# A change to a kernel

A Trainium2 kernel in raw Bass. Each change is traced through the code before it is run; then its result is given, and at the end why.

## The inputs

From the reference program:

~~~python
D_MODEL = 1024
BATCH = 1
SEQ = 512
DEPTH = 1
CHUNK = 64
CONV_CH = D_MODEL
CONV_WIDTH = 31
SG_WIDTH = D_MODEL
SG_HEADS = 8
SG_HEAD_DIM = SG_WIDTH // SG_HEADS
SG_BLOCK = 128
N_GROUPS = 4
EXPERTS_PER_GROUP = 8
N_EXPERTS = N_GROUPS * EXPERTS_PER_GROUP
TOP_K = 2
D_EXPERT = D_MODEL // 2
EXPERT_BLOCK = 256
IN_COLS = 2 * CONV_CH + 2 * SG_WIDTH + 2 * D_MODEL
EPS = 1e-6
N_HEADS_A = 8
HEAD_DIM_A = 64
N_IDX_HEADS = 16
IDX_DIM = 64
TOPK_MAX = 256
N_HEADS_B = 8
QK_NOPE_DIM = 64
QK_ROPE_DIM = 32
V_DIM_B = 64
Q_LORA = 384
KV_LORA = 256
D_MIX = N_HEADS_A * HEAD_DIM_A + N_HEADS_B * V_DIM_B
D_FF = 2816
ROPE_THETA = 10000.0
Q_BLOCK = 128
PROJ_SIZES = (
    N_HEADS_A * HEAD_DIM_A,
    HEAD_DIM_A,
    HEAD_DIM_A,
    N_IDX_HEADS * IDX_DIM,
    IDX_DIM,
    N_IDX_HEADS,
    Q_LORA,
    KV_LORA,
    QK_ROPE_DIM,
)
D_PROJ = sum(PROJ_SIZES)
_drawn_inputs = setup_inputs
def setup_inputs(seed=0):
    out = dict(first_inputs(seed))
    for name, value in second_inputs(seed + 1).items():
        if name != "x":
            out[name + "_2"] = value
    return out
def setup_inputs(seed=0):
    import zlib
    import numpy as np
    out = dict(_drawn_inputs(seed))
    spreads = {}
    factors = {'conv_ln_g': 2.897,
     'sg_ln_g': 3.708,
     'sg_ln_b': 3.307,
     'b_sg': 4.55,
     'b_router_group': 3.818,
     'b_router_expert': 4.312,
     'g_q_lat_2': 5.801,
     'g_kv_lat_2': 3.269,
     'g_ffn2_2': 3.158}
    for name, (base, spread) in spreads.items():
        noise = np.random.default_rng([zlib.crc32(name.encode()), seed]).standard_normal(out[name].shape)
        drawn = base * np.exp(spread * noise) if base else spread * noise
        out[name] = __import__('jax').numpy.asarray(drawn.astype(out[name].dtype))
    for name, factor in factors.items():
        out[name] = (out[name] * factor).astype(out[name].dtype)
    return out
~~~

## The kernel

This version passes the check below. Parts that the changes do not touch are left out, as marked.

~~~python
from contextlib import ExitStack
import numpy as np
import concourse.bass as bass
from concourse import mybir
P = 128
T = 512
TT = T // P
D = 1024
KT = D // P
EPS = 1e-6
CONV_W = 31
PAD = CONV_W - 1
# ... lines 13 to 16 left out
GROUPS, PER_GROUP = 4, 8
EXPERTS = GROUPS * PER_GROUP
D_EXP = 512
TOP = 2
CAP, CAP_BITS = 64, 6
PASSES = (TOP * T) // CAP + EXPERTS
FF = 2816
FT = FF // P
HALF = D // 2
# ... lines 26 to 38 left out
WSLOTS = 3
# ... lines 40 to 45 left out
AX = mybir.AxisListType
# ... lines 47 to 59 left out
K_ID, K_ONE, K_UP, K_RA, K_RB = 0, 128, 256, 384, 512
# ... lines 61 to 91 left out
        return np.arange(T, dtype=np.float32)[None, :] * inv.astype(np.float32)[:, None]
# ... lines 93 to 102 left out
def program(nc, A, out):
    with ExitStack() as ctx:
        def sb(name, n, dt=F32):
            return ctx.enter_context(nc.sbuf_tensor(name, [P, n], dt))
        def sem(name):
            return ctx.enter_context(nc.semaphore(name))
# ... lines 109 to 114 left out
        e_int = sb("expert_of_pass", 2 * PASSES, I32)
        mix_gain = sb("mix_gain", 8)
        g_cur = [sb(f"gather_now{b}", 1, I32) for b in range(2)]
# ... lines 118 to 120 left out
        gather_row = sb("gather_row", PASSES + 4, I32)
# ... lines 122 to 140 left out
        ident, ones = const[:, K_ID:K_ID + P], const[:, K_ONE:K_ONE + P]
        at = {}
# ... lines 143 to 165 left out
        with ExitStack() as c1:
            hhi_ = c1.enter_context(nc.sbuf_tensor("h_hi", [P, KT * T], F32R))
            hlo_ = c1.enter_context(nc.sbuf_tensor("h_lo", [P, KT * T], F32R))
            with nc.sbuf_tensor("arena1", [P, AR + 112], F32) as ar1:
# ... lines 170 to 206 left out
        mix_rows = ar1[:, 1280:1408]
# ... lines 208 to 219 left out
        xg = [ar1[:, 24576 + b * 512:24576 + b * 512 + 512] for b in range(2)]
        y_tok = hx_[:, :].rearrange("p (t j d) -> p t j d", t=TT, j=TOP)
# ... lines 222 to 227 left out
        psum = ctx.enter_context(nc.psum_tensor("psum", [P, 8, T], F32))
        def bank(g, m):
            return psum[:, 4 * (g % 2) + m, :]
        consts_in = sem("consts_in")
# ... lines 232 to 237 left out
        w_hi = sem("w_hi_ready")
        w_lo = sem("w_lo_ready")
# ... lines 240 to 246 stand in the diff
        wsg_t = sem("w_sg_transposed")
        wsg_r = sem("w_sg_ready")
# ... lines 249 to 271 left out
        sq_r = sem("square_ready")
# ... lines 273 to 292 left out
        def square(eng, src, gain=1.0):
            if cnt["sq_act"] >= 2:
                eng.wait_ge(sq_u, cnt["sq_act"] - 1)
            eng.activation(sq[:, cnt["sq_act"] % 2, :], src, ACT.Square, scale=gain).then_inc(sq_r, 1)
# ... lines 297 to 301 left out
        def sum_squares(eng, b, n=KT):
            for k in range(n):
                eng.wait_ge(sq_r, cnt["sq_pe"] + 1)
                eng.matmul(psum[:, b, :], ones, sq[:, cnt["sq_pe"] % 2, :], start=(k == 0),
# ... lines 306 to 356 left out
        def on_diagonal(eng, scales, n):
            eng.tensor_tensor(diag.rearrange("p (t q) -> p t q", q=P), ident.unsqueeze(1).to_broadcast([P, TT, P]),
                              scales.unsqueeze(2).to_broadcast([P, TT, P]), ALU.mult).then_inc(diag_r, 1)
# ... lines 360 to 364 left out
        def spread(eng, n, bt):
            eng.wait_ge(diag_r, SPREAD_AT[n])
            eng.matmul(psum[:, bt, :], ones, diag, start=True, stop=True).then_inc(bc_r, 1)
# ... lines 368 to 407 left out
        def mul_chunk(eng, c0, k, g, kts, xh, xl, first, last, i=0, step=0, ms=range(4)):
# ... lines 409 to 421 left out
        def mul_groups(eng, c0, g0, n, xh, xl):
# ... lines 423 to 425 left out
            lo = 1 if g0 < 2 else 0
# ... lines 427 to 451 left out
        def sp_vectors(sp):
# ... lines 453 to 457 left out
            sp.dma_start(tap_rows[0:CONV_W, :], A["conv_w"][0]).then_inc(vec_in, 16)
        def sp_block1(sp):
            sp.dma_start(const[:, 0:K_UP], A["consts"][:, 0:K_UP]).then_inc(consts_in, 16)
            for t in range(TT):
                sp.dma_start(x_tok[:, t, :], A["x"][0, t * P:(t + 1) * P, :]).then_inc(x_in[t], 16)
# ... lines 463 to 474 left out
            sp.dma_start(wsg_in, A["w_sg"].rearrange("o h q k -> q (o h) k")).then_inc(sg_in, 16)
# ... lines 476 to 478 left out
            sp.dma_start(const[:, K_UP:K_N], A["consts"][:, K_UP:K_N]).then_inc(tables_in, 16)
# ... lines 480 to 482 left out
            with nc.allow_non_contiguous_dma(reason="gains in the order of the gathered rows"):
                for h in range(2):
                    sp.dma_start(row_gain[:, :].rearrange("p (c h) -> p h c", h=2)[:, h, :],
                                 A["norm_ffn_g"].rearrange("o (h p c) -> (o h) p c", h=2, c=4)[h]).then_inc(tables_in, 16)
# ... lines 487 to 490 left out
            for c in range(18, 48):
                load_in(c)
                if c in (20, 24, 28, 32):
                    r = c - 20
                    sp.wait_ge(pad_r, 3)
                    sp.dma_start(y_dram.rearrange("(p r) d -> p r d", p=P)[:, r:r + 4, :],
                                 junk[:, :].unsqueeze(1).to_broadcast([P, 4, HALF])).then_inc(moe["prepared"], 16)
            for c0, name in ((C_SGO, "w_sg_out"), (C_CVO, "w_conv_out"), (C_WO, "w_out")):
                wv = A[name].rearrange("o (k p) n -> p (o k) n", p=P)
# ... lines 500 to 517 left out
        def mul_rows(eng, c, g, kts, xh, xl, first, last):
# ... lines 519 to 521 left out
            for a, t in tiles_:
                f = slice(t * P, t * P + P)
                o, kt, end = bank(g, t), kts[a], last and a == CK - 1
                eng.matmul(o, xh[kt][:, f], whi[:, s, a, :], start=(first and a == 0), stop=False)
                eng.matmul(o, xl[kt][:, f], whi[:, s, a, :], start=False, stop=False)
                mm = eng.matmul(o, xh[kt][:, f], wlo[:, s, a, :], start=False, stop=end)
                if end and t < TT - 1:
# ... lines 529 to 536 stand in the diff
                if t == 0:
                    pe.wait_ge(vec_r, 1)
                for k in range(KT):
# ... lines 540 to 559 left out
            def sum_spatial():
                pe.wait_ge(wsg_r, 2)
                for q in range(2):
                    mm = pe.matmul(psum[:, 2 + q, :], ones, wsgT[:, 4 * q:4 * q + 4, :].rearrange("p h q -> p (h q)"),
# ... lines 564 to 670 left out
        def act_block1(act):
# ... lines 672 to 718 left out
            def mix_high(ks):
                for k in ks:
# ... lines 721 to 724 left out
                act.activation(conv[:, k, :], psum[:, k, :], ACT.Silu, bias=col("conv_ln_b", k),
                               scale=col("conv_ln_g", k)).then_inc(c_r, 1)
# ... lines 727 to 733 stand in the diff
                act.activation(stat(X_INV, t), stat(X_SQ, t), ACT.Sqrt, bias=eps_col, scale=1.0 / D).then_inc(rroot_r, 1)
                act.wait_ge(rinv_r, t + 1)
# ... lines 736 to 963 left out
        moe = {n: sem("moe_" + n) for n in (
            "h_tok", "h_dram", "scale", "exp_in", "exp", "onehot", "rank", "pos", "table",
# ... lines 966 to 968 left out
        w_gu = [sem(f"moe_gate_up_in{b}") for b in range(WSLOTS)]
# ... lines 970 to 972 left out
        idx_r = sem("moe_index_ready")
        wr_in = sem("router_in")
        h_dram = nc.dram_tensor("normed_rows", (2 * T, HALF), F32, kind="Internal").ap()
        y_dram = nc.dram_tensor("expert_rows", (2 * TOP * T, HALF), F32, kind="Internal").ap()
        SC = [0]
        def scratch(*dims):
            n = int(np.prod(dims))
            o = SC[0]
            SC[0] += n
            assert SC[0] <= 2560
            t = raw_[:, o:o + n]
            if len(dims) == 2:
                t = t.rearrange("p (a b) -> p a b", b=dims[1])
            if len(dims) == 3:
                t = t.rearrange("p (a b c) -> p a b c", b=dims[1], c=dims[2])
            return t
        lg = scratch(TT, NR)
        g_max, g_sel, g_w, v1, v2, i1, i2, den = (scratch(TT, 1) for _ in range(8))
        token_scale = scratch(TT, 1)
        g_tmp, g_hot = scratch(TT, GROUPS), scratch(TT, GROUPS)
        e_all = scratch(TT, GROUPS, PER_GROUP)
        es, e_tmp, e_hot = scratch(TT, PER_GROUP), scratch(TT, PER_GROUP), scratch(TT, PER_GROUP)
        ex = scratch(TT, GROUPS + 1)
        hot = [scratch(TT, EXPERTS) for _ in range(TOP)]
        hots, place = scratch(TT, EXPERTS), scratch(TT, EXPERTS)
        w_tok = [scratch(TT, 1) for _ in range(TOP)]
        pos_f = scratch(TT, TOP)
# ... lines 1000 to 1010 stand in the diff
        def iota(n):
            return const[:, K_IOTA:K_IOTA + n]
        def last_pair(eng):
            return eng.value_load(sched[0:1, S_LAST:S_LAST + 1], min_val=EXPERTS - 3, max_val=PASSES - 3) + 1
        def expert_rows(name, e, k):
            src = A[name].rearrange("o e (h p k) n -> (o e) p h k n", p=P, k=k)
            return src[e] if isinstance(e, int) else src[bass.ds(e, 1)].rearrange("o p h k n -> p (o h) k n")
        def load_gate_up(sp, e, b):
            for h, landed in enumerate((w_gu, w_gu2)):
                for w, name in enumerate(("w_expert_gate", "w_expert_up")):
                    src = A[name].rearrange("o e (h p k) n -> (o e) h p k n", p=P, k=KT // 2)
                    src = src[e, h] if isinstance(e, int) else src[bass.ds(e, 1), h].rearrange("o p k n -> p (o k) n")
# ... lines 1023 to 1026 left out
        def sp_router(sp):
            wv = A["w_router_group"].rearrange("o (k p) e -> p (o k) e", p=P)
            we = A["w_router_expert"].rearrange("o (k p) e -> p (o k) e", p=P)
            with nc.allow_non_contiguous_dma(reason="router weights"):
                sp.dma_start(wr[:, :, 0:GROUPS], wv).then_inc(wr_in, 16)
                sp.dma_start(wr[:, :, GROUPS:NR], we).then_inc(wr_in, 16)
                sp.dma_start(br[:, 0:GROUPS], A["b_router_group"].to_broadcast([P, GROUPS])).then_inc(wr_in, 16)
                sp.dma_start(br[:, GROUPS:NR], A["b_router_expert"].to_broadcast([P, EXPERTS])).then_inc(wr_in, 16)
        def sp_moe(sp):
# ... lines 1036 to 1043 left out
            for t in range(TT):
                sp.wait_ge(moe["h_tok"], t + 1)
                sp.dma_start(h_dram[2 * P * t:2 * P * (t + 1), :].rearrange("(p h) d -> p (h d)", h=2),
                             h_tok[:, t, :]).then_inc(moe["h_dram"], 16)
            sp.wait_ge(moe["h_dram"], 16 * TT)
            load_gate_up(sp, 2, 2)
            sp.wait_ge(moe["tables"], 2)
            sp.dma_start(junk[:, :], A["consts"][:, K_I2:K_ALL]).then_inc(moe["prepared"], 16)
# ... lines 1052 to 1057 left out
            with sp.Fori(1, EXPERTS // WSLOTS) as i:
                for b in range(WSLOTS):
                    reload(i * WSLOTS + b, b, sched[0:1, bass.ds(S_END + WSLOTS * i - WSLOTS + b, 1)])
            for e in range(EXPERTS // WSLOTS * WSLOTS, EXPERTS):
# ... lines 1062 to 1065 left out
            sp.dma_start(sq_[:, :], A["norm_final_g"].rearrange("(o d) -> o d", o=1).to_broadcast([P, D])).then_inc(tables_in, 16)
        def load_rows(sp, t):
            sp.dma_start(y_tok[:, t, :, :].rearrange("p j d -> p (j d)"),
                         y_dram[2 * TOP * P * t:2 * TOP * P * (t + 1), :].rearrange(
                             "(p r) d -> p (r d)", r=2 * TOP)).then_inc(y_in[t], 16)
# ... lines 1071 to 1083 left out
        def pe_moe(pe):
# ... lines 1085 to 1108 left out
            def turn(n, b):
                pe.wait_ge(gathered[b], 16 * (n // 2 + 1) if isinstance(n, int) else n * 8 + (16 - 8 * b))
                if not isinstance(n, int) or n >= 2:
                    pe.wait_ge(moe["x"], n - 1)
                for c in range(4):
                    mm = pe.transpose(psum[:, b, c * P:(c + 1) * P], xg[b].rearrange("p (i c) -> p c i", c=4)[:, c, :], ident)
                mm.then_inc(moe["x_t"], 1)
            def gate_up(n, b, w, halfway, turns):
                for k in range(KT):
                    if k == KT // 2:
                        if halfway is not None:
                            halfway()
                        pe.wait_ge(w_gu2[w], turns * 32 + 32)
                    for q in range(2):
                        mm = pe.matmul(psum[q * CAP:(q + 1) * CAP, 2 + b, :].rearrange("p (w n) -> p w n", w=2),
                                       xgT[b][:, k % 4, (k // 4) * CAP:(k // 4 + 1) * CAP],
                                       wgu[w][:, :, k, q * 256:(q + 1) * 256], start=(k == 0), stop=(k == KT - 1))
                mm.then_inc(moe["gu"], 1)
            def down(n, b, w):
                for k in range(4):
                    for q in range(2):
                        mm = pe.matmul(psum[q * CAP:(q + 1) * CAP, 6 + b, :],
                                       heT[b][:, k % 2, (k // 2) * CAP:(k // 2 + 1) * CAP],
                                       wd[w][:, k, q * T:(q + 1) * T], start=(k == 0), stop=(k == 3))
                mm.then_inc(moe["pass"], 1)
            def turns_of(n):
                return pe.value_load(sched[0:1, n:n + 1] if isinstance(n, int) else sched[0:1, bass.ds(S_TURN + n, 1)],
                                     min_val=0, max_val=EXPERTS // WSLOTS)
            def slot_of(n):
                return pe.value_load(sched[0:1, S_SLOT + n:S_SLOT + n + 1] if isinstance(n, int)
                                     else sched[0:1, bass.ds(S_SLOT + n, 1)], min_val=0, max_val=WSLOTS - 1)
            def first_half(n, b, halfway):
                turns, slot = turns_of(n), slot_of(n)
                def gate_up_of(w):
                    pe.wait_ge(w_gu[w], turns * 32 + 32)
                    gate_up(n, b, w, halfway, turns)
                pe.wait_ge(moe["x"], n + 1)
                with pe.If(slot < 1):
                    gate_up_of(0)
                with pe.Else():
                    with pe.If(slot < 2):
                        gate_up_of(1)
                    with pe.Else():
                        gate_up_of(2)
# ... lines 1153 to 1158 left out
            def second_half(n, b):
# ... lines 1160 to 1164 left out
                if not isinstance(n, int) or n >= 2:
# ... lines 1166 to 1173 left out
            def two(i):
                for b in range(2):
                    n = 2 * i + b
                    first_half(n + 1, 1 - b, lambda: turn_h(n, b))
                    turn(n + 2, b)
                    second_half(n, b)
            pe.sem_inc(moe["pass"], 1)
# ... lines 1181 to 1189 stand in the diff
                with pe.If(i * 2 + 2 < total):
                    two(i)
            n = last_pair(pe)
            hold_clock(pe, 5, 9)
            first_half(n + 1, 1, lambda: turn_h(n, 0))
# ... lines 1195 to 1198 left out
            for t in range(TT):
                for b in range(2):
                    pe.wait_ge(moe["y"], n + 1 + max(b, int(t == 1)))
                    for q in range(2):
                        half = slice(q * CAP, q * CAP + CAP)
# ... lines 1204 to 1206 left out
        def act_moe(act):
# ... lines 1208 to 1223 left out
            def pass2(n, b):
                act.wait_ge(moe["gu"], n + 2)
                if not isinstance(n, int) or n >= 2:
# ... lines 1227 to 1234 left out
            total = act.value_load(sched[0:1, S_END + EXPERTS - 1:S_END + EXPERTS], min_val=EXPERTS, max_val=PASSES)
# ... lines 1236 to 1239 left out
        def dve_moe(dve):
            dve.wait_ge(tables_in, 48)
            dve.tensor_tensor(both_gains, gain_of("norm_final_g"), gain_of("g_ffn1_2"), ALU.mult).then_inc(gain_r, 1)
            dve.wait_ge(w_lo, C_WO + 8)
# ... lines 1244 to 1251 stand in the diff
                dve.wait_ge(rows_t, 3 * KT + k + 1)
                dve.wait_ge(lg_u, k - 3)
# ... lines 1254 to 1259 left out
            def bc(t, n):
                return t.to_broadcast([P, TT, n])
            def counts(n):
                return iota(n).unsqueeze(1).to_broadcast([P, TT, n])
            def link(ins):
                dlink(dve, ins)
            def first_max(vals, n, best, where, one_hot, tmp):
                link(dve.tensor_reduce(best, vals, AX.X, ALU.max))
                link(dve.tensor_tensor(tmp, vals, bc(best, n), ALU.is_equal))
                link(dve.scalar_tensor_tensor(out=tmp, in0=tmp, scalar=-AWAY, in1=counts(n), op0=ALU.mult, op1=ALU.add))
                link(dve.tensor_reduce(where, tmp, AX.X, ALU.min))
                link(dve.tensor_tensor(one_hot, tmp, bc(where, n), ALU.is_equal))
# ... lines 1272 to 1274 left out
            link(dve.tensor_tensor(lg, lg, br.unsqueeze(1).to_broadcast([P, TT, NR]), ALU.add))
            gl = lg[:, :, 0:GROUPS]
            first_max(gl, GROUPS, g_max, g_sel, g_hot, g_tmp)
            link(dve.tensor_tensor(e_all, lg[:, :, GROUPS:NR].rearrange("p t (g j) -> p t g j", g=GROUPS),
                                   g_hot.unsqueeze(3).to_broadcast([P, TT, GROUPS, PER_GROUP]), ALU.mult))
            link(dve.tensor_reduce(es, e_all.rearrange("p t g j -> p t j g"), AX.X, ALU.add))
# ... lines 1281 to 1283 left out
            for j, i_ in enumerate((i1, i2)):
                link(dve.scalar_tensor_tensor(out=i_, in0=g_sel, scalar=float(PER_GROUP), in1=i_, op0=ALU.mult,
                                              op1=ALU.add))
                link(dve.tensor_tensor(hot[j], ids.unsqueeze(1).to_broadcast([P, TT, EXPERTS]), bc(i_, EXPERTS),
                                       ALU.is_equal))
# ... lines 1289 to 1292 left out
            link(dve.tensor_reduce(g_w, ex[:, :, 0:GROUPS], AX.X, ALU.add))
            link(dve.tensor_scalar(den, ex[:, :, GROUPS:GROUPS + 1], 1.0, None, ALU.add))
            link(dve.tensor_tensor(den, den, g_w, ALU.mult))
            link(dve.reciprocal(w_tok[0], den))
# ... lines 1297 to 1308 stand in the diff
                link(dve.tensor_tensor(hot[j], hot[j], place, ALU.mult))
                link(dve.tensor_reduce(pos_f[:, :, j:j + 1], hot[j], AX.X, ALU.add))
            link(dve.tensor_copy(pos, pos_f))
# ... lines 1312 to 1324 stand in the diff
                ins = dve.tensor_tensor(
                    held[:, :, 1, :].rearrange("p (t j) n -> p t j n", j=TOP)[:, :, j, :],
# ... lines 1327 to 1335 stand in the diff
            link(dve.tensor_scalar(scatter_row[:, :], slots[:, 0, :], BIG, None, ALU.add))
            link(dve.tensor_scalar(e_int[:, 0:NPS], scatter_row[:, :], 1, None, ALU.arith_shift_right))
# ... lines 1338 to 1343 stand in the diff
            link(dve.tensor_scalar(sched[:, S_TURN:S_TURN + PASSES], e_int[:, 0:PASSES], 5, None, ALU.arith_shift_right))
            link(dve.scalar_tensor_tensor(out=sched[:, S_SLOT:S_SLOT + PASSES], in0=sched[:, S_TURN:S_TURN + PASSES],
                                          scalar=-float(WSLOTS), in1=e_of, op0=ALU.mult, op1=ALU.add))
            link(dve.memset(sched[:, S_TURN + PASSES:S_TURN + PASSES + 1], (EXPERTS - 1) // WSLOTS))
            link(dve.memset(sched[:, S_SLOT + PASSES:S_SLOT + PASSES + 1], (EXPERTS - 1) % WSLOTS))
            link(dve.tensor_scalar(e_int[:, 0:1], p_end[:, EXPERTS - 1:EXPERTS], -3.0, None, ALU.add))
            link(dve.tensor_scalar(sched[:, S_LAST:S_LAST + 1], e_int[:, 0:1], 1, None, ALU.bitwise_or))
            dve.tensor_copy(sched[:, S_END:S_END + EXPERTS], p_end).then_inc(moe["tables"], 1)
            dve.wait_ge(moe["tables"], 2)
            gain_bc = row_gain[:, :].rearrange("p (c h) -> p c h", h=2).unsqueeze(3).to_broadcast([P, 4, 2, CAP])
# ... lines 1354 to 1364 left out
            def weighted(n, b):
                dve.wait_ge(moe["pass"], n + 2)
                if not isinstance(n, int) or n >= 2:
                    dve.wait_ge(scattered[b], (n - b) * 8)
                w = row_weight[:, n:n + 1] if isinstance(n, int) else row_weight[:, bass.ds(n, 1)]
# ... lines 1370 to 1380 left out
            total = dve.value_load(sched[0:1, S_END + EXPERTS - 1:S_END + EXPERTS], min_val=EXPERTS, max_val=PASSES)
# ... lines 1382 to 1389 left out
            dve.sem_inc(moe["drained"], 1)
# ... lines 1391 to 1396 left out
            dve.sem_inc(moe["drained"], 1)
# ... lines 1398 to 1409 left out
        def pool_moe(pool):
            pool.wait_ge(lg_u, KT)
            pool.memset(ar1[:, 24576:25600], 0.0).then_inc(idx_r, 1)
            pool.wait_ge(moe["tables"], 1)
            pool.wait_ge(moe["h_dram"], 16 * TT)
# ... lines 1415 to 1426 stand in the diff
                if not isinstance(n, int) or n >= 2:
                    pool.wait_ge(scattered[b], (n - b) * 8)
                pool.tensor_copy(s_cur[b][:, :], s).then_inc(idx_r, 1)
                pool.wait_ge(idx_r, 2 * n + 6)
                pool.wait_ge(moe["y"], n + 1)
                pool.sem_inc(moe["begun"], 1)
# ... lines 1433 to 1438 stand in the diff
            pool.wait_ge(moe["tables"], 2)
            def two(i):
# ... lines 1441 to 1444 left out
            total = pool.value_load(sched[0:1, S_END + EXPERTS - 1:S_END + EXPERTS], min_val=EXPERTS, max_val=PASSES)
# ... lines 1446 to 1452 left out
            pool.sem_inc(moe["done"], 1)
            pool.wait_ge(moe["prepared"], 80)
            for b in range(2):
                pool.tensor_copy(token_col[:, b:b + 1], gather_row[:, bass.ds(n + b, 1)]).then_inc(idx_r, 1)
                pool.wait_ge(idx_r, 2 * n + 5 + 2 * b)
                pool.sem_inc(moe["begun"], 1)
                pool.tensor_scalar(hot_of[b], junk[:, :], const[:, K_HALF:K_HALF + 1], token_col[:, b:b + 1], ALU.add,
                                   ALU.is_equal).then_inc(idx_r, 1)
            pool.wait_ge(idx_r, 2 * n + 8)
            pool.sem_inc(moe["hot"], 2)
# ... lines 1463 to 1469 left out
        over_root = stat_std[:, :].unsqueeze(1).to_broadcast([P, 2, T])
        def sp_ffn(sp, j):
            gate = A[f"w{j + 1}_gate_2"].rearrange("o (k p) n -> p (o k) n", p=P)
            up = A[f"w{j + 1}_up_2"].rearrange("o (k p) n -> p (o k) n", p=P)
            down = A[f"w{j + 1}_down_2"].rearrange("o (k p) n -> p (o k) n", p=P)
            H = CN // 2
            def load_group(g, i=0, ks=range(4)):
                c = (g + 2 * i) * H
                cols = slice(c, c + H) if isinstance(c, int) else bass.ds(c, H)
                for k in ks:
                    load_chunk(sp, C_UP[j] + 4 * g + k + 8 * i, (C_UP[j] + k) % RAW, gate[:, 2 * k:2 * k + 2, cols],
                               up[:, 2 * k:2 * k + 2, cols])
            if j == 0:
                sp.wait_ge(moe["drained"], 1)
                load_group(0, ks=(0,))
                sp.wait_ge(moe["drained"], 2)
                load_group(0, ks=(1,))
                sp.wait_ge(moe["spread"], TT)
                load_group(0, ks=(2, 3))
# ... lines 1489 to 1493 left out
            if j:
                sp.dma_start(sq_[:, :], A["g_final_2"].rearrange("(o d) -> o d", o=1).to_broadcast([P, D])).then_inc(
# ... lines 1496 to 1653 left out
            if j == 0:
                split_lo(dve, C_MIX, 0, n=NARROW)
                residual_rows(dve, 1, 1, C_DN[0] + 2 * N_UP, 0.5)
# ... lines 1657 to 1663 stand in the diff
        qa = tiles(ar3[:, 0:2048])
        mixb = tiles(ar3[:, 2048:6144])
        KK, KV, CKV, CQ = 1, 2, 3, 5
# ... lines 1667 to 1683 left out
        best = stat_mean[:, 0:24].rearrange("p (b e) -> p b e", e=8)
        ropes = [(mixb[:, KK, :], "A"), (mixb[:, KV, :], "B")]
        ropes += [(qi[:, k, :], "A") for k in range(8)] + [(qa[:, k, :], "A") for k in range(4)]
        R_KV, R_QI, R_QA = 2, 2, 10
        rot_of = {"A": const[:, K_RA:K_RA + P], "B": const[:, K_RB:K_RB + P]}
        cos_of = {"A": const[:, K_CA:K_CA + T], "B": const[:, K_CBT:K_CBT + T]}
        sin_of = {"A": const[:, K_SA:K_SA + T], "B": const[:, K_SB:K_SB + T]}
# ... lines 1691 to 1703 left out
        lat_sq = [sq[:, 0, :], sq[:, 1, :]] + [cosb[:, k, :] for k in range(3)]
# ... lines 1705 to 1716 left out
        units += [("A", h, b) for b in range(TT) for h in range(HA)]
# ... lines 1718 to 1725 left out
        ROUNDS = TOPK // 8
        AMONG, STEPS, AHEAD, BEHIND = (15, 16, 17, 18, 19), 6, 38, 70
        def sp_mix(sp):
# ... lines 1729 to 1761 left out
            for g in range(2):
                for k in range(4):
                    load_chunk(sp, C_MO + 4 * g + k, (C_MO + k) % RAW,
                               wo[:, 2 * MO_K[k]:2 * MO_K[k] + 2, CN * g:CN * g + CN])
                    if g == 1 and k == 1:
                        sp.wait_ge(w_used, C_MIX + 20)
                        sp.dma_start(q_turn, A["consts"][:, K_Q:K_Q + P]).then_inc(mx["q_in"], 16)
                        sp.dma_start(after_groups[:, 1024:2048], A["consts"][:, K_Q + P:K_I2]).then_inc(mx["q_in"], 16)
# ... lines 1770 to 1808 left out
        def weigh(pe, u):
            kind, h, b = units[u]
            if kind == "A" and b == 0:
                pe.wait_ge(mx["lo"], h // 2 + 1)
# ... lines 1813 to 1822 left out
        def pe_mix(pe):
# ... lines 1824 to 1834 left out
            def index_pair(p):
# ... lines 1836 to 1842 left out
                for j in range(2):
                    rows = slice(64 * j, 64 * j + 64)
# ... lines 1845 to 1856 stand in the diff
                    pe.wait_ge(diag_r, LATENTS_AT + n)
                    pe.matmul(psum[:, 1 + n, :], ones, lat_diag[n], start=True, stop=True).then_inc(bc_r, 1)
# ... lines 1859 to 1928 left out
            for half in range(2):
                group_read(pe, G_MO + half - 2)
                for k in range(4):
                    if half == 0:
                        pe.wait_ge(mx["lo"], (4, 4, 6, 8)[k])
# ... lines 1934 to 1938 left out
        def act_mix(act):
# ... lines 1940 to 1952 left out
            def rows_of_kv():
# ... lines 1954 to 1956 left out
                act.activation(wi_tok, kv_ps[:, :, HQ:HQ + HI], ACT.Copy, scale=float(HI * 64) ** -0.5).then_inc(
# ... lines 1958 to 1965 left out
            def square_latents():
                group_read(act, G_MIX + 3)
                act.wait_ge(mx["rope"], R_QA)
                for k in range(5):
                    act.activation(lat_sq[k], mixb[:, (CQ + k) if k < 3 else (CKV + k - 3), :], ACT.Square).then_inc(sq_r, 1)
# ... lines 1971 to 2018 left out
            def high(n):
                act.wait_ge(at_["out"], part_done[n])
                act.activation(ohi[:, out_tile(n), :], psum[:, 4 + n % 4, :], ACT.Copy).then_inc(mx["hi"], 1)
# ... lines 2022 to 2035 left out
        def dve_mix(dve):
            dsts = [ar3[:, 2560:4096], ar3[:, 18688:20736], ar3[:, 20736:22784], ar3[:, 4096:6144], ar3[:, 0:2048]]
            def read_group(g):
                dve.wait_ge(w_used, C_MIX + 4 * g + 4)
                b, n = 4 * ((G_MIX + g) % 2), 4 if g else NARROW // P
                dve.tensor_tensor(tiles(dsts[g]), psum[:, b:b + n, :],
                                  stat_std[:, :].unsqueeze(1).to_broadcast([P, n, T]), ALU.mult).then_inc(
# ... lines 2043 to 2069 left out
            def sines_of_queries():
                for r in range(R_QA, len(ropes)):
                    dve.wait_ge(mx["rot"], r + 1)
                    dve.tensor_tensor(sine_of_query[r - R_QA], psum[:, rot_bank[r], :], sin_of["A"], ALU.mult).then_inc(
# ... lines 2074 to 2080 left out
            def accumulate(q):
                if q == 0:
                    dve.wait_ge(mx["kv_tok"], 2)
                for j in range(2):
                    for i, b in enumerate((3, 2, 1)):
# ... lines 2086 to 2098 left out
            def choose(i):
                r, b = i // 6, i % 3 + 1
                if i % 6 < 3:
                    if r:
                        dve.wait_ge(mx["marked"], 3 * r - 3 + b)
                    dve.max(best[:, b - 1, :], sc[b]).then_inc(mx["best"], 1)
                    return
                dve.wait_ge(mx["best"], 3 * r + b)
                dve.match_replace(sc[b], best[:, b - 1, :], sc[b], MARK).then_inc(mx["marked"], 1)
                if r == ROUNDS - 1:
                    dve.wait_ge(mx["marked"], 3 * r + b)
# ... lines 2110 to 2116 left out
            def invert_latents():
                dve.wait_ge(std_r, 2)
                dlink(dve, dve.reciprocal(small[:, LAT:LAT + 2 * TT], small[:, LAT:LAT + 2 * TT]))
                for n in range(2):
                    dve.tensor_tensor(lat_diag[n].rearrange("p (t q) -> p t q", q=P),
                                      ident.unsqueeze(1).to_broadcast([P, TT, P]),
                                      stat(LAT + TT * n).unsqueeze(2).to_broadcast([P, TT, P]), ALU.mult).then_inc(diag_r, 1)
            def latents():
                group_read(dve, G_MIX + 3)
                for n, (name, first, k_n) in enumerate((("g_q_lat_2", CQ, 3), ("g_kv_lat_2", CKV, 2))):
                    dve.wait_ge(bc_r, LATENTS_AT + n)
                    for k in range(k_n):
                        dve.scalar_tensor_tensor(out=mixb[:, first + k, :], in0=mixb[:, first + k, :], scalar=col(name, k),
                                                 in1=psum[:, 1 + n, :], op0=ALU.mult, op1=ALU.mult).then_inc(mx["lat"], 1)
            for c in range(3, 20):
# ... lines 2132 to 2142 left out
                if c == 12:
                    rope(range(6, 10))
                for q in idx_after.get(c, ()):
# ... lines 2146 to 2157 stand in the diff
            for r in range(2):
                dve.wait_ge(mx["q_rot"], r + 1)
                dve.tensor_tensor(q_pr[:, r, :], psum[:, 6 + r, :], q_sin, ALU.mult).then_inc(mx["q_rot_read"], 1)
# ... lines 2161 to 2164 left out
            def softmax_in(u):
                kind, h, b = units[u]
                S = P * (b + 1)
                if kind == "B":
                    bias, scale = const[:, K_CB + 384 - P * b:K_CB + 512], float(HQ) ** -0.5
                else:
                    bias, scale = triangle if b == 0 else sc[b], float(HDA) ** -0.5
# ... lines 2172 to 2179 left out
            def low(n):
                dve.wait_ge(mx["hi"], n + 1)
                dve.tensor_tensor(olo_k[out_tile(n)], psum[:, 4 + n % 4, :], ohi[:, out_tile(n), :].bitcast(F32),
                                  ALU.subtract).then_inc(mx["lo"], 1)
# ... lines 2184 to 2190 left out
            late = 6 * ROUNDS - BEHIND - 6
            for u in range(len(units) + 3):
# ... lines 2193 to 2198 left out
                choose_to(BEHIND + 6 + late * min(u + 1, NB) // NB)
# ... lines 2200 to 2212 left out
        def pool_mix(pool):
            pool.wait_ge(tables_in, 48)
            pool.wait_ge(w_used, C_MIX)
            for r in range(R_QA):
                group_read(pool, G_MIX + rot_group[r])
# ... lines 2218 to 2223 stand in the diff
            pool.wait_ge(mx["k_pe"], HB)
            for r in range(R_QA, len(ropes)):
# ... lines 2226 to 2329 left out
~~~

## The check

Each version is built for the chip and then run in the instruction-level simulator with its race detector on. The run must end, and the outputs must be finite and agree with the reference within bounds. A version can fail by a data race, a semaphore race, a deadlock, NaN or inf, wrong values, a read of memory that it has not written, or a refusal by the build. The simulator fills memory that was never written with NaN and refuses most reads of bytes that still belong to an earlier tile. The race detector takes semaphore waits and drains, with what follows from them, as order. Queue order serves between TensorE's matmuls and transposes, except in the row-tile case below; on another engine it does not order a compute instruction's write after an earlier compute instruction's read, whatever the distance. It also counts as data races, when nothing orders them, two engines on one PSUM bank and 32-partition quadrant, reads included; two matmuls from different row tiles of one tiling mode into one bank and quadrant; and two Pool instructions in which different Q7 cores both read or both write the same 16 partitions, the cores being counted from each operand's start partition. A wait on an engine's compute instruction covers its earlier compute instructions. Most reads of SBUF or PSUM bytes last written under another tensor's name are refused, padding included.

## Change 1, to the kernel above

~~~diff
--- before.py
+++ after.py
@@ -240,7 +240,6 @@
         w_used = sem("w_used")
         evac = [sem("psum_group_read0"), sem("psum_group_read1")]
         x_in = [sem(f"x_in{t}") for t in range(TT)]
-        mixg_in = sem("mix_gain_row_in")
         xb_r = sem("x_with_bias_ready")
         xb_out = sem("x_with_bias_stored")
         sg_in = sem("w_sg_in")
@@ -529,8 +528,7 @@
                     mm.then_inc(row_done, 1)
             mm.then_inc(w_used, 1)
         def pe_block1(pe):
-            pe.wait_ge(consts_in, 16)
-            pe.wait_ge(mixg_in, 16)
+            pe.wait_ge(consts_in, 32)
             pe.transpose(psum[:, 7, 0:KT], mix_rows[0:KT, :], ident[0:KT, 0:KT]).then_inc(vec_t, 1)
             for t in range(TT):
                 pe.wait_ge(rn_r, t + 1)
@@ -727,7 +725,7 @@
             def conv_high(k):
                 act.wait_ge(c_r, k + 1)
                 act.activation(shi[:, k, :], conv[:, k, :], ACT.Copy).then_inc(hi_r, 1)
-            act.dma_start(mix_rows[0:KT, :], A["norm_mix_g"].rearrange("o (k p) -> (o k) p", p=P)).then_inc(mixg_in, 16)
+            act.dma_start(mix_rows[0:KT, :], A["norm_mix_g"].rearrange("o (k p) -> (o k) p", p=P)).then_inc(consts_in, 16)
             act.wait_ge(eps_r, 1)
             for t in range(TT):
                 act.wait_ge(rsq_r, t + 1)
@@ -1000,11 +998,10 @@
         n_tok, n_pass, p_end, p_base = (scratch(EXPERTS) for _ in range(4))
         ids = scratch(EXPERTS)
         NA, NPS = TT * TOP, PASSES + 4
-        slot_f, pass_f, choice = scratch(TT, TOP), scratch(TT, TOP), scratch(TT, TOP)
+        choice = scratch(TT, TOP)
         held = scratch(NA, 2, NPS)
         slot_hot = sq_[:, :].rearrange("p (a s) -> p a s", s=P)
         pass_hot = stat_mean[:, 0:NA * NPS].rearrange("p (a n) -> p a n", n=NPS)
-        over = scratch(EXPERTS, T // CAP)
         e_of = scratch(PASSES)
         late = raw_[:, 2560:2560 + PASSES * EXPERTS].rearrange("p (n e) -> p n e", e=EXPERTS)
         pos = pos_i[:, :].rearrange("p (t j) -> p t j", j=TOP)
@@ -1181,9 +1178,10 @@
             pe.sem_inc(moe["gu"], 1)
             hold_clock(pe, 7, 13)
             turn(0, 0)
+            pe.wait_ge(moe["x"], 1)
+            pe.wait_ge(w_gu[0], 32)
+            gate_up(0, 0, 0, lambda: turn(1, 1), 0)
             pe.wait_ge(moe["tables"], 2)
-            turn(1, 1)
-            first_half(0, 0, None)
             two(0)
             total = pe.value_load(sched[0:1, S_END + EXPERTS - 1:S_END + EXPERTS], min_val=EXPERTS, max_val=PASSES)
             with pe.Fori(1, PASSES // 2) as i:
@@ -1244,8 +1242,6 @@
             for j in range(TOP):
                 dve.tensor_scalar(choice[:, :, j:j + 1], const[:, K_TOK:K_TOK + TT].unsqueeze(2), float(TOP), j - BIG,
                                   ALU.mult, ALU.add)
-            dve.tensor_scalar(over, iota(T // CAP).unsqueeze(1).to_broadcast([P, EXPERTS, T // CAP]), float(CAP), None,
-                              ALU.mult)
             dve.tensor_scalar(ids, iota(EXPERTS), -AWAY * (PER_GROUP + 1.0), None, ALU.add)
             residual_rows(dve, 0, 1, C_WO + 8)
             for k in (5, 7):
@@ -1297,12 +1293,12 @@
             link(dve.tensor_tensor(w_tok[1], w_tok[0], ex[:, :, GROUPS:GROUPS + 1], ALU.mult))
             dve.wait_ge(moe["rank"], 1)
             link(dve.tensor_reduce(n_tok, psum[:, 1, P:2 * P].rearrange("p (t e) -> p e t", e=EXPERTS), AX.X, ALU.add))
-            link(dve.tensor_tensor(over, n_tok.unsqueeze(2).to_broadcast([P, EXPERTS, T // CAP]), over, ALU.is_gt))
-            link(dve.tensor_reduce(n_pass, over, AX.X, ALU.add))
-            link(dve.tensor_scalar(n_pass, n_pass, 1.0, None, ALU.max))
+            full = e_int[:, 0:EXPERTS]
+            link(dve.tensor_scalar(full, n_tok, float(CAP - 1), None, ALU.add))
+            link(dve.tensor_scalar(full, full, -CAP, None, ALU.bitwise_and))
+            link(dve.tensor_scalar(n_pass, full, float(CAP), None, ALU.max))
             link(dve.tensor_tensor_scan(p_end, ones[:, 0:EXPERTS], n_pass, 0.0, ALU.mult, ALU.add))
             link(dve.tensor_tensor(p_base, p_end, n_pass, ALU.subtract))
-            link(dve.tensor_scalar(p_base, p_base, float(CAP), None, ALU.mult))
             link(dve.tensor_tensor(place, psum[:, 1, 0:TT * EXPERTS].rearrange("p (t e) -> p t e", e=EXPERTS),
                                    p_base.unsqueeze(1).to_broadcast([P, TT, EXPERTS]), ALU.add))
             for j in range(TOP):
@@ -1312,13 +1308,12 @@
             link(dve.tensor_scalar(e_int[:, 0:NA], pos_i[:, :], CAP - 1, None, ALU.bitwise_and))
             link(dve.tensor_scalar(e_int[:, NA:2 * NA], pos_i[:, :], CAP_BITS, None, ALU.arith_shift_right))
             flat = "p t j -> p (t j)"
-            link(dve.tensor_copy(slot_f.rearrange(flat), e_int[:, 0:NA]))
-            link(dve.tensor_copy(pass_f.rearrange(flat), e_int[:, NA:2 * NA]))
+            slot_now, pass_now = e_int[:, 0:NA], e_int[:, NA:2 * NA]
             for q in range(P // CAP):
                 dve.tensor_tensor(slot_hot[:, :, q * CAP:(q + 1) * CAP], iota(CAP).unsqueeze(1).to_broadcast([P, NA, CAP]),
-                                  slot_f.rearrange(flat).unsqueeze(2).to_broadcast([P, NA, CAP]), ALU.is_equal)
+                                  slot_now.unsqueeze(2).to_broadcast([P, NA, CAP]), ALU.is_equal)
             link(dve.tensor_tensor(pass_hot, iota(NPS).unsqueeze(1).to_broadcast([P, NA, NPS]),
-                                   pass_f.rearrange(flat).unsqueeze(2).to_broadcast([P, NA, NPS]), ALU.is_equal))
+                                   pass_now.unsqueeze(2).to_broadcast([P, NA, NPS]), ALU.is_equal))
             dve.tensor_tensor(held[:, :, 0, :], pass_hot, choice.rearrange(flat).unsqueeze(2).to_broadcast([P, NA, NPS]),
                               ALU.mult)
             for j in range(TOP):
@@ -1327,9 +1322,9 @@
                     pass_hot.rearrange("p (t j) n -> p t j n", j=TOP)[:, :, j, :],
                     w_tok[j].to_broadcast([P, TT, NPS]), ALU.mult)
             ins.then_inc(moe["pos"], 1)
+            link(dve.tensor_scalar(p_end, p_end, 1.0 / CAP, None, ALU.mult))
             link(dve.tensor_tensor(late, p_end.unsqueeze(1).to_broadcast([P, PASSES, EXPERTS]),
                                    iota(PASSES).unsqueeze(2).to_broadcast([P, PASSES, EXPERTS]), ALU.is_le))
-            link(dve.tensor_reduce(e_of, late, AX.X, ALU.add))
             dve.wait_ge(moe["table"], 1)
             half = const[:, K_HALF:K_HALF + 1]
             slots = psum[:, 1, 256:256 + 2 * NPS].rearrange("p (f n) -> p f n", f=2)
@@ -1338,6 +1333,7 @@
             dve.tensor_scalar(gather_row[:, :], e_int[:, 0:NPS], 2.0, half, ALU.mult, ALU.add).then_inc(moe["tables"], 1)
             link(dve.tensor_scalar(scatter_row[:, :], scatter_row[:, :], 2.0, half, ALU.mult, ALU.add))
             link(dve.tensor_copy(row_weight[:, :], slots[:, 1, :]))
+            link(dve.tensor_reduce(e_of, late, AX.X, ALU.add))
             link(dve.tensor_scalar(e_of, e_of, float(EXPERTS - 1), None, ALU.min))
             dve.wait_ge(moe["tables"], 1)
             link(dve.tensor_scalar(e_int[:, 0:PASSES], e_of, 11.0, None, ALU.mult))
@@ -1415,12 +1411,16 @@
             def gather(n, b):
                 if not isinstance(n, int) or n >= 2:
                     pool.wait_ge(moe["x_t"], n - 1)
-                g = gather_row[:, n:n + 1] if isinstance(n, int) else gather_row[:, bass.ds(n, 1)]
-                pool.tensor_copy(g_cur[b][:, :], g).then_inc(idx_r, 1)
-                first = isinstance(n, int) and n < 3
-                pool.wait_ge(idx_r, 2 + n if first else 2 * n - 1)
+                if isinstance(n, int) and n < 2:
+                    now = gather_row[:, n:n + 1]
+                    pool.sem_inc(idx_r, 1)
+                else:
+                    g = gather_row[:, n:n + 1] if isinstance(n, int) else gather_row[:, bass.ds(n, 1)]
+                    now = g_cur[b][:, 0:1]
+                    pool.tensor_copy(g_cur[b][:, :], g).then_inc(idx_r, 1)
+                    pool.wait_ge(idx_r, 4 if isinstance(n, int) and n == 2 else 2 * n - 1)
                 pool.sem_inc(moe["begun"], 1)
-                pool.indirect_dma_start(xg[b], None, h_dram[:, :], bass.IndirectOffsetOnAxis(ap=g_cur[b][:, 0:1], axis=0),
+                pool.indirect_dma_start(xg[b], None, h_dram[:, :], bass.IndirectOffsetOnAxis(ap=now, axis=0),
                                         bounds_check=2 * T - 1, oob_is_err=False).then_inc(gathered[b], 16)
             def scatter(n, b):
                 s = scatter_row[:, n:n + 1] if isinstance(n, int) else scatter_row[:, bass.ds(n, 1)]
@@ -1433,6 +1433,7 @@
                 pool.indirect_dma_start(y_dram[:, :], bass.IndirectOffsetOnAxis(ap=s_cur[b][:, 0:1], axis=0), y_row[b], None,
                                         bounds_check=2 * TOP * T - 1, oob_is_err=False).then_inc(scattered[b], 16)
             pool.wait_ge(moe["prepared"], 64)
+            pool.wait_ge(idx_r, 1)
             gather(0, 0)
             gather(1, 1)
             gather(2, 0)
@@ -1657,7 +1658,7 @@
         mx = {n: sem("mix_" + n) for n in (
             "w_uq_in", "w_ukv_in", "rot", "rot_read", "cos", "rope", "kv_t", "kv_tok", "idx", "relu", "acc",
             "lat", "q", "q_raw", "q_rot", "q_rot_read", "q_cos", "q_rope", "q_in", "nope", "nope_in", "k_pe", "v", "v_in",
-            "best", "marked", "hi", "lo")}
+            "best", "marked", "hi", "lo", "lat_sum")}
         q_rope_in = [(mx["q_in"], 96), (sem("mix_q_rope_in"), 64)]
         at_ = {n: sem("att_" + n) for n in ("score", "max", "exp", "inverse", "p_pool", "p_dve", "p_t", "p_t_in", "out")}
         kv_cols = [sem(f"mix_columns_in{k}") for k in range(4)]
@@ -1845,12 +1846,11 @@
                     pe.matmul(psum[:, phase_of[q] + 2 * (p % 2) + j, 0:S], qi[rows, q, b * P:b * P + P],
                               kz[rows, 2 + j, 0:S], start=True, stop=True).then_inc(mx["idx"], 1)
             def sum_latents():
-                for n, ks in enumerate(((0, 1, 2), (3, 4))):
-                    pe.wait_ge(sq_r, ks[-1] + 1)
+                for n in range(2):
+                    pe.wait_ge(mx["lat_sum"], n + 2)
                     for t in range(TT):
-                        for k in ks:
-                            mm = pe.matmul(psum[:, n, 64 * t:64 * t + 64], lat_sq[k][:, t * P:t * P + P],
-                                           ones[:, 0:64], start=(k == ks[0]), stop=(k == ks[-1]))
+                        mm = pe.matmul(psum[:, n, 64 * t:64 * t + 64], lat_sq[3 * n][:, t * P:t * P + P], ones[:, 0:64],
+                                       start=True, stop=True)
                     mm.then_inc(sq_u, 1)
             def spread_latents():
                 for n in range(2):
@@ -2146,12 +2146,12 @@
                     accumulate(q)
                 if c == 17:
                     invert_latents()
+                if c == 18:
+                    latents()
                 if c in AMONG:
                     if c == AMONG[0]:
                         mask_corners()
                     choose_to(STEPS * (c - AMONG[0] + 1))
-                if c == 18:
-                    latents()
             choose_to(AHEAD)
             sines_of_queries()
             choose_to(BEHIND)
@@ -2218,6 +2218,12 @@
                 if r >= 3:
                     pool.wait_ge(mx["rope"], r - 2)
                 pool.tensor_tensor(cos_at(r), ropes[r][0], cos_of[ropes[r][1]], ALU.mult).then_inc(mx["cos"], 1)
+            for a, b, n in ((0, 1, 2), (0, 2, 3), (3, 4, 5)):
+                pool.wait_ge(sq_r, n)
+                if b == 2:
+                    pool.wait_ge(mx["lat_sum"], 1)
+                pool.tensor_tensor(lat_sq[a], lat_sq[a], lat_sq[b], ALU.add).then_inc(mx["lat_sum"], 1)
+            pool.wait_ge(mx["lat_sum"], 3)
             pool.wait_ge(mx["acc"], 2 * N_IDX)
             for h in range(HB):
                 pool.tensor_copy(kB[pe_rows, h, :], mixb[pe_rows, KV, :]).then_inc(mx["k_pe"], 1)
~~~

### Trace

1. Hunks in order.
 - `mixg_in` is dropped. The ACT load of `mix_rows` now increments `consts_in`, and PE waits for 32.
 - Scratch loses `slot_f`, `pass_f` and `over`, 8+8+256 columns.
 - PE start of the expert passes: `first_half(0, 0, None)` becomes a bare `gate_up` on slot 0 with `turn(1, 1)` at its middle, ahead of the `tables` wait. Banks 0, 1, 2; semaphores `x`, `w_gu[0]`, `gathered`.
 - DVE router: pass counts become row counts by integer rounding in `e_int`; the one-hots compare with int32; `p_end` is scaled later; the `e_of` reduction moves later.
 - Pool `gather`: passes 0 and 1 use `gather_row` directly, with a `sem_inc(idx_r, 1)`. One wait `idx_r` 1 is added.
 - Mix: new `lat_sum`; Pool adds the latent squares; PE uses one matmul per token tile; `latents()` runs before `choose_to` at c = 18.

2. `consts_in`. SP adds 16 for `const[:, 0:K_UP]` and ACT adds 16 for `mix_rows`. Can 32 be reached with one load missing? The Trainium skill's DMA page warns that partial counts of two DMAs can mix. Here the only printed increments total 32, so `pe.wait_ge(consts_in, 32)` is met only when both have landed. A wait for 16 elsewhere would be ambiguous; no printed line has one, though block-1 lines of the other engines are left out. The ACT load stands before `act.wait_ge(eps_r, 1)` and PE already needed it at this point, so no new cycle appears. One semaphore goes and one comes, so the count is unchanged.

3. Row counts. PASSES = 1024/64 + 32 = 48, and `e_int` has 96 columns, so `e_int[:, 0:32]` fits. For n_tok = 0: 63 & -64 = 0, max 64 gives 64. For 1: 64. For 64: 127 & -64 = 64. For 65: 128. These are 64 times the old pass counts. `p_end` is the running sum and `p_base` is already in rows, so the removed multiplication is accounted for. `place` = rank + base as before. fp32 in and int32 out is the conversion that `e_int[:, 0:PASSES]` from `e_of` uses. The bitwise immediate is a raw pattern by the skill's scalar page; -64 as an int32 pattern clears the low six bits. Whether the builder encodes a negative integer there is not shown by a printed line; this remains a small risk of refusal.

4. Who reads `p_end` unscaled or scaled? The unscaled reader is the `p_base` subtraction, linked. `p_end * 1/64` is exact and linked before `late`, which compares passes. The last-pair value and the `S_END` copy come later and see passes. The values agree with the old ones.

5. `slot_now` and `pass_now` alias `e_int[:, 0:16]`. The two writers are linked. `full` occupied these bytes, but the linked `n_pass` instruction has read it. The next overwrite is `e_int[:, 0:NPS]`, after the table. Is the unlinked `slot_hot` read ordered before it? The following `pass_hot` is linked, and a wait on a later DVE instruction covers the earlier two. An fp32 stream against an int32 stream under `is_equal` is arithmetic: by the skill's Vector page integers are converted, exactly below 2^24. Values are at most 63 and 47.

6. `e_of` after `late`. `late` is written by a linked instruction and spans raw columns 2560 to 4095. The reduction now follows `row_weight`, still before `min` and before the `tables` increment to 2. Its bytes must survive the `table` wait. The printed gate-up load of expert 2 waits only for `h_dram`, so it would have been free to meet the old use as well; it goes to `wgu`, not to scratch. Nothing printed writes `late` in between. The shrunken scratch stays under the 2560 assertion.

7. PE without `tables` 2. Pass 0 always belongs to expert 0, since each expert has at least 64 rows: slot 0, turn 0. The waits match the old branch: `x` 1, `w_gu[0]` 32, and `w_gu2[0]` 0*32+32 at k = 4. The bare call needs no `sched`. `two(0)`, which reads `sched`, remains behind `tables` 2.

8. Bank 1 is the sharp point. DVE copies `row_weight` from `slots[:, 1, :]` in bank 1 after it has incremented `tables` to 1. Pool may gather from `tables` 1, and `prepared` 64 is met by the four early stores, so `gathered[1]` does not order the `row_weight` read before the transposes of `turn(1, 1)`. Is there another order? `pe.wait_ge(moe["x"], 1)` now stands before `gate_up`. The evacuation that uses `gain_bc` is set up in `dve_moe` after `dve.wait_ge(moe["tables"], 2)`; its body is left out, but the gain belongs to the gathered rows that feed `xgT`, which is what `x` signals. So `x` 1 follows the linked `row_weight` copy, and bank 1 is free. The same chain covers bank 2 and the early `gu` increment.

9. Does the nested turn deadlock? `turn(1, 1)` waits for `gathered[1]` 16 only, since n < 2. Pool's gather(1) has no `x_t` wait, and gather(2) waits for `x_t` 1, given by `turn(0, 0)`. The first `gate_up` reads `xgT[0]`, already signalled by `x` 1. The transposes go to bank 1 while the accumulation is in bank 2, so its start bits stay. The `x_t` and `gu` totals stay the same.

10. Pool counts. The memset makes `idx_r` 1, and the new wait for 1 precedes every `sem_inc`, so only the memset meets it; it orders the zero fill before both gathers into `xg`. Then 2, 3 by `sem_inc`, 4 by gather(2)'s copy, whose wait is 4. gather(3): 5 against 2*3-1 = 5. scatter(0): 6 against 6. gather(4): 7 against 7. A middle gather keeps 2n-1. `gather_row` is written before `tables` 1, which Pool waits for, and has no later writer, so the asynchronous index reads are safe. Its column slice still takes one int32 per partition through dim 0. g_cur[0] is first written in gather(2).

11. Latents on Pool. The adds are 0+=1 at `sq_r` 2, 0+=2 at `sq_r` 3 and `lat_sum` 1, 3+=4 at `sq_r` 5. PE waits `lat_sum` 2 and reads `lat_sq[0]`, then 3 and reads `lat_sq[3]`; 3*n gives 0 and 3. The in-place chain is ordered by the wait for 1; the third add touches other tiles. All 128 partitions start at 0, so each Q7 core keeps its own 16. Operands are SBUF, so Pool is legal. `ones` serves as a plain fp32 operand elsewhere, and the old matmul paired it with these tiles, which points to fp32 tiles.

12. Does `sq_r` count from zero here? The removed PE waits used 3 and 5, so the numbering agrees. ACT squares only after `rope` 10, when the ten cosine products are consumed, so `cosb` is free.

13. Reuse and cycles. Pool's later `cos_at(10..)` writes follow its own `lat_sum` 3 wait and `k_pe`. Overwriters of the added operands that follow `sq_u` are covered, since PE waited for the Pool adds first. Pool waits on ACT's squares, which wait on `rope` 10, already supplied by Pool's first loop: no cycle. Each 64-column matmul is a complete group, so start and stop both true are right; `sq_u` still gains 2.

14. `latents()` before `choose_to(24)` at c = 18: it waits for `bc_r`, fed by `diag_r` from c = 17. The choosing instructions wait for DVE's own `best` and `marked`. No printed PE step before `spread_latents` needs those marks.

15. Forecast: a pass. The riskiest new access is the transpose into bank 1 against DVE's late read, closed by `pe.wait_ge(moe["x"], 1)` ahead of `gate_up`. What remains open is an unseen waiter on `consts_in`, the negative bitwise immediate, and the hidden start of `sq_r`.

Verdict before the run: it passes the check (chance of passing: 77 in 100).

### Result

The version passed the check. It also gave the right result on a Trainium2 chip.

## Why change 1 passed

A near version failed with a data race:

~~~text
RaceCondition: Serialization hazard (Pool instruction with Q7 core 4 reading SBUF partitions 64-79 then Pool instruction with Q7 core 0 reading SBUF partitions 64-79): the earlier instruction is Pool instruction #172 and engine Pool is only synchronized with Pool instructions through #170 when the current instruction issues; two Q7 cores both reading, or both writing, the same 16 SBUF partitions at the same time can corrupt data and hang the Pool engine (seen on trn2 hardware). Make the Pool engine wait for the earlier instruction's completion before it issues the current one.
Earlier instruction:
[cut]
~~~

From that version to this one:

~~~diff
--- before.py
+++ after.py
@@ -2224,4 +2224,5 @@
                     pool.wait_ge(mx["lat_sum"], 1)
                 pool.tensor_tensor(lat_sq[a], lat_sq[a], lat_sq[b], ALU.add).then_inc(mx["lat_sum"], 1)
+            pool.wait_ge(mx["lat_sum"], 3)
             pool.wait_ge(mx["acc"], 2 * N_IDX)
             for h in range(HB):
~~~

The most fragile place is where the new Pool adds meet Pool's next work. The adds on `lat_sq` use whole tiles starting at partition 0, so core 4 serves partitions 64-79. The next Pool compute instructions printed are `pool.tensor_copy(kB[pe_rows, h, :], mixb[pe_rows, KV, :])`; the value of `pe_rows` is left out. Cores are counted from each operand's start, so a copy that starts at partition 64 gives 64-79 to core 0.

The near version lacks only `pool.wait_ge(mx["lat_sum"], 3)`. Its message names core 4, then core 0, reading partitions 64-79. The earlier instruction is #172, and Pool is synchronized only through #170. Likely #170 is the first add, covered by the wait for 1, #172 the third, and the later instruction the first copy; the message text is cut before it names them.

`pool.wait_ge(mx["acc"], 2 * N_IDX)` did not order it. The third add raises `lat_sum` to 3, so the wait covers it and the earlier adds.

The deciding rule comes from the message: two cores must not both read, or both write, the same 16 partitions unless Pool waits for the earlier instruction. The Trainium skill adds that consecutive Pool instructions are no barrier between cores. This version passed the check and was right on a chip.

The trace in hindsight. The forecast was right. One reason in step 13 is wrong: Pool's first loop does not supply `rope` 10, since it raises `cos` and itself waits on `rope`; the run ended, so the conclusion of no cycle stands. Step 11 looked at Q7 cores, but only among the adds, all starting at partition 0. Step 13 quoted the `lat_sum` 3 wait for the later `cos_at` writes; neither step compared the third add with the `k_pe` copies, where the near version broke. The last step ranked the bank 1 transpose riskiest.

Step 8 rested on the left-out body that increments `x`, and step 10 on the left-out order in Pool's `two`. The pass settles for the build and this run the doubts about the negative bitwise immediate, the start of `sq_r` and an unseen waiter on `consts_in`.

To carry over. When Pool work on whole tiles is inserted before Pool work on a partition slice, compare the operands' start partitions and check that Pool waits on the inserted work's last increment, even if the two share no data.
